# A change to a kernel

A Trainium2 kernel in Tile. Each change is traced through the code before it is run; then its result is given, and at the end why.

## The inputs

From the reference program:

~~~python
D_MODEL = 1024
BATCH = 1
SEQ = 512
DEPTH = 1
HEAD_DIM = 64
DSA_HEADS = 8
DIFF_HEADS = 4
DIFF_DIM = 64
IDX_HEADS = 8
IDX_DIM = 64
TOPK_MAX = 256
D_FF = 4 * D_MODEL
ROPE_THETA = 10000.0
EPS = 1e-6
Q_BLOCK = 128
NEG = -1e30
DSA_W = DSA_HEADS * HEAD_DIM
DIFF_W = DIFF_HEADS * 2 * DIFF_DIM
MIX_W = DSA_W + DIFF_W
IN_SIZES = (DSA_W, DSA_W, DSA_W,
            IDX_HEADS * IDX_DIM, IDX_DIM, IDX_HEADS,
            DIFF_W, DIFF_W, DIFF_W)
IN_COLS = int(sum(IN_SIZES))
SPLIT_POINTS = tuple(int(v) for v in np.cumsum(IN_SIZES)[:-1])
f32 = jnp.float32
N_HEADS_ATTN = 8
N_KV_HEADS = 2
HEAD_DIM_ATTN = 64
ATTN_GROUP = N_HEADS_ATTN // N_KV_HEADS
WINDOW = 128
ATTN_BLOCK = WINDOW
N_REL_BUCKETS = 32
REL_MAX_DISTANCE = 128
N_HEADS_MLSTM = 4
HEAD_DIM_MLSTM = 128
MLSTM_CHUNK = 64
CONV_WIDTH = 5
ATTN_Q_W = N_HEADS_ATTN * HEAD_DIM_ATTN
ATTN_KV_W = N_KV_HEADS * HEAD_DIM_ATTN
MLSTM_W = N_HEADS_MLSTM * HEAD_DIM_MLSTM
MLSTM_GATE_W = 2 * 2 * N_HEADS_MLSTM
def setup_inputs(seed=0):
    out = dict(first_inputs(seed))
    for name, value in second_inputs(seed + 1).items():
        if name != "x":
            out[name + "_2"] = value
    return out
def setup_inputs(seed=0):
    import zlib
    import numpy as np
    out = dict(_drawn_inputs(seed))
    spreads = {}
    factors = {'g_post_mix': 2.721,
     'g_pre_mlp': 2.857,
     'g_post_mlp': 2.903,
     'lambda_q1': 8.0,
     'norm1_g_2': 8.0,
     'attn_q_gain_2': 8.0,
     'attn_k_gain_2': 8.0,
     'attn_sink_2': 8.0,
     'rel_bias_table_2': 2.926,
     'mlstm_conv_b_2': 64.0,
     'mlstm_out_gain_2': 8.0,
     'merge_b_2': 8.0,
     'norm2_g_2': 4.714,
     'b_router_group_2': 5.27,
     'b_router_expert_2': 7.163}
    for name, (base, spread) in spreads.items():
        noise = np.random.default_rng([zlib.crc32(name.encode()), seed]).standard_normal(out[name].shape)
        drawn = base * np.exp(spread * noise) if base else spread * noise
        out[name] = __import__('jax').numpy.asarray(drawn.astype(out[name].dtype))
    for name, factor in factors.items():
        out[name] = (out[name] * factor).astype(out[name].dtype)
    return out
~~~

## The kernel

This version passes the check below. Parts that the changes do not touch are left out, as marked.

~~~python
import math
from contextlib import ExitStack
import numpy as np
import concourse.bass as bass
import concourse.tile as tile
from concourse import mybir
F32 = mybir.dt.float32
F32R = mybir.dt.float32r
BF16 = mybir.dt.bfloat16
I32 = mybir.dt.int32
U32 = mybir.dt.uint32
AF = mybir.ActivationFunctionType
ALU = mybir.AluOpType
AX = mybir.AxisListType
PSUM = bass.MemoryType.PSUM
DRAM = bass.MemoryType.DRAM
P = 128
S = 512
NT = S // P
D = 1024
KD = D // P
# ... lines 22 to 76 left out
def tile_kernel(tc, I, out, dbg=None, stop=None):
# ... lines 78 to 80 left out
    const = root.enter_context(tc.tile_pool(name="const", bufs=1))
    small = root.enter_context(tc.tile_pool(name="small", bufs=4))
    wpool = tc.alloc_tile_pool(name="wpool", bufs=1)
    apool = tc.alloc_tile_pool(name="apool", bufs=1)
    hpool = tc.alloc_tile_pool(name="hpool", bufs=1, side="right")
    PS = {"pool": None, "lay": None}
    ident = const.tile([P, 128], F32, name="ident")
# ... lines 88 to 93 left out
    def uid():
        ctr[0] += 1
        return ctr[0]
    def psum_layout(**lay):
# ... lines 98 to 100 left out
        if lay:
            PS["pool"] = tc.alloc_tile_pool(name=f"ps{uid()}", bufs=1, space=PSUM, reuse_waits="tile")
# ... lines 103 to 106 left out
        nc.tensor.matmul(ps, ah, bh, start=first, stop=False)
        nc.tensor.matmul(ps, ah, bl, start=False, stop=False)
        nc.tensor.matmul(ps, al, bh, start=False, stop=last)
    def split(hi, lo, src, scale=None, lo_eng=nc.vector):
        if scale is None:
            nc.scalar.activation(hi, src, AF.Copy)
            return lo_eng.tensor_tensor(lo, src, hi.bitcast(F32), op=ALU.subtract)
        nc.scalar.activation(hi, src, AF.Copy, scale=scale)
        return nc.vector.scalar_tensor_tensor(lo, src, scale, hi.bitcast(F32), op0=ALU.mult, op1=ALU.subtract)
    WK = 2
    NRAW, NWS = 3, 12
    wload, lo_engine = [None], [nc.vector]
# ... lines 119 to 126 left out
        pool, tag, bufs = to
# ... lines 128 to 135 left out
    def lin_tok(A, w2d, cols, evac, KT=KD, r0=0, W=None):
        n = sum(c[1] for c in cols)
        W = W or weights(w2d, r0, KT, cols)
# ... lines 139 to 149 left out
    def lin_T(A, w2d, cols, evac, KT=KD, halves=None, W=None):
        nf = sum(c[1] for c in cols) // P
        W = W or weights(w2d, 0, KT, cols)
        def blk(ps, f, c0, c1, ks=range(KT)):
# ... lines 154 to 160 left out
        if halves:
            pss = [bank(tag) for tag in halves]
# ... lines 163 to 187 left out
    def run(*gens):
        for g in gens:
            for _ in g:
                pass
# ... lines 192 to 195 left out
        live = [[g, n, 0] for g, n in gens]
# ... lines 197 to 210 left out
    def transpose4(src, nblk=4):
        ps = bank("t")
# ... lines 213 to 229 left out
    def norm_to_A(xt, grow, t):
# ... lines 231 to 235 left out
        ss = small.tile([P, 1], F32, tag="ss", name=f"ss{uid()}")
        nc.vector.tensor_tensor(ss, s2[:, 0:1], s2[:, 1:2], op=ALU.add)
        rs = rstd(ss, 1, 1.0 / D)
        for c in range(2):
            cl = slice(c * 512, (c + 1) * 512)
# ... lines 241 to 253 left out
        if dbg is not None and name in dbg:
# ... lines 255 to 260 left out
    hp = nrm.enter_context(tc.tile_pool(name="nrm1", bufs=1))
    gv = hpool.tile([P, D], F32, tag="h", bufs=2, name="gv")[0:KD, 0:P]
# ... lines 263 to 267 left out
    for t in range(NT):
        xt.append(hp.tile([P, D], F32, name=f"xt{t}"))
# ... lines 270 to 276 left out
    for t in range(NT):
        for half in range(2):
            ps = transpose4(xt[t][:, half * 512:(half + 1) * 512])
            for j in range(4):
                k = half * 4 + j
                split(Ah[:, k, t * P:(t + 1) * P], Al[:, k, t * P:(t + 1) * P], ps[:, j * P:(j + 1) * P],
                      scale=gx[:, k:k + 1])
    for t in range(NT):
        h = hpool.tile([P, D], F32, tag="h", bufs=2, name=f"h{uid()}")
        ss = small.tile([P, 1], F32, tag="ss", name=f"ss{uid()}")
# ... lines 287 to 293 left out
    ap1 = att.enter_context(tc.tile_pool(name="att1", bufs=1, reuse_waits="tile"))
# ... lines 295 to 324 left out
    apA = spa.enter_context(tc.tile_pool(name="sparse", bufs=1, reuse_waits="tile"))
# ... lines 326 to 335 left out
        nc.vector.tensor_tensor(dst, t1, t2, op=ALU.add)
# ... lines 337 to 342 left out
    def ev_idx0(t, ps):
# ... lines 344 to 349 left out
        def post():
            tp = transpose4(r[:, 256:384], 1)
            cl = slice(t * P, (t + 1) * P)
# ... lines 353 to 358 left out
    def ev_rope(dst):
        def ev(t, ps):
            r = a2("r")
            rope(r.rearrange("p (h d) -> p h d", d=64), ps, t, 8)
            def post():
                tp = transpose4(r)
# ... lines 365 to 398 left out
    def softmax_scores(q, k, b, mask, scale, accum=None):
        n = (b + 1) * P
        ps = bank("s")
# ... lines 402 to 410 left out
        ps = transpose4(p, b + 1)
# ... lines 412 to 414 left out
    def pipeline(items, *stages):
        st = {}
        for i in range(len(items) + len(stages) - 1):
# ... lines 418 to 420 left out
            yield
    mt = {}
    oaT = big(apA, "oaT")
    def a_qk(it, _):
# ... lines 425 to 431 left out
    def a_pv(it, pT):
# ... lines 433 to 439 left out
        if h % 4 == 3:
            rc = small.tile([P, 4], F32, tag="rc4", name=f"rca{uid()}")
# ... lines 442 to 446 left out
        if h == 7:
            ps = transpose4(mt["a"])
            nc.scalar.activation(oaT[:, :, b * P:(b + 1) * P], ps.rearrange("p (j t) -> p j t", t=P), AF.Copy)
# ... lines 450 to 452 left out
    def d_qk(it, _):
# ... lines 454 to 456 left out
        acc = small.tile([P, 2], F32, tag="acc", bufs=8, name=f"acc{uid()}")
        p = [softmax_scores(qdT[o:o + 64, h, b * P:(b + 1) * P], kdT[o:o + 64, h, :n], b, mask, 0.125,
                            acc[:, k:k + 1]) for k, o in enumerate((0, 64))]
        rc = small.tile([P, 2], F32, tag="rc", bufs=8, name=f"rc{uid()}")
        nc.vector.reciprocal(rc, acc)
        nc.vector.tensor_scalar(rc[:, 1:2], rc[:, 1:2], nlam, None, op0=ALU.mult)
        nc.scalar.activation(p[1][:, :n], p[1][:, :n], AF.Copy, scale=rc[:, 1:2])
        nc.vector.scalar_tensor_tensor(p[0][:, :n], p[0][:, :n], rc[:, 0:1], p[1][:, :n], op0=ALU.mult, op1=ALU.add)
        return p[0]
    def d_pv(it, pT):
# ... lines 467 to 475 left out
        ss = small.tile([P, 4], F32, tag="ss4", name=f"ssd{b}")
        m = a2("mt")
        for h in range(4):
            nc.scalar.activation(m[:, h * P:(h + 1) * P], o_ps[:, h * P:(h + 1) * P], AF.Square,
                                 accum_out=ss[:, h:h + 1])
        rs = rstd(ss, 4, 1.0 / 128)
# ... lines 482 to 484 left out
        ps = transpose4(m)
        split(mixh[:, 4:8, b * P:(b + 1) * P], mixl[:, 4:8, b * P:(b + 1) * P],
              ps.rearrange("p (j t) -> p j t", t=P))
        blocks[0] += 1
    y = yq.tile([P, NT, D], F32, tag="y", name="y")
    w_out = I["w_out"][0]
    w_up = I["w_up"][0]
    def out_a(c):
        return lin_tok(A, w_out, [(c * 512, 512)],
                       lambda t, ps: nc.scalar.activation(y[:, t, c * 512:(c + 1) * 512], ps, AF.Copy), KT=4)
    bh = lambda nh: [(b, h) for b in range(NT) for h in range(nh)]
    run(lin_tok(A, w_in, cols_i, ev_idx0, W=per_row(us)), lin_tok(A, w_in, [(O_QI + 256, 256)], ev_idx1),
        lin_tok(A, w_in, [(O_QA, 512)], ev_rope(qaT)))
    weave((chain(lin_tok(A, w_in, [(O_KA, 512)], ev_rope(kaT)),
                 lin_tok(A, w_in, [(O_VA, 512)], lambda t, ps: nc.scalar.activation(
                     va[:, t, :, 0:64], ps.rearrange("p (h d) -> p h d", d=64), AF.Copy, scale=rx[:, t:t + 1]))), 16),
          (chain(scores(), best(1)), 40))
    weave((chain(lin_tok(A, w_in, [(O_VD, 512)], lambda t, ps: nc.scalar.activation(
                     vd[:, t, :], ps, AF.Copy, scale=rx[:, t:t + 1])),
# ... lines 504 to 507 left out
    for c in range(4):
        split(mixh[:, c, :], mixl[:, c, :], oaT[:, c, :])
    spa.close()
    xp = tc.alloc_tile_pool(name="xp", bufs=1, side="right", reuse_waits="tile")
    x1 = xp.tile([P, NT, D], F32, name="x1")
    for t in range(NT):
        nc.sync.dma_start(x1[:, t, :], x_in[t * P:(t + 1) * P, :])
    nrm = ExitStack()
    hp = nrm.enter_context(tc.tile_pool(name="nrm2", bufs=1, side="right", reuse_waits="tile"))
    g_post = load_row(hp, I["g_post_mix"], D, bufs=1)
    g_pre2 = load_row(hp, I["g_pre_mlp"], D, tag="grow2", bufs=1)
    def add_normed(t, y0, y1, st, g, gn):
        ss = small.tile([P, 1], F32, tag="ss", name=f"ss{uid()}")
        nc.vector.tensor_tensor(ss, st[:, 0, t:t + 1], st[:, 1, t:t + 1], op=ALU.add)
        rs = rstd(ss, 1, 1.0 / D)
        for c, (src, dst) in enumerate((y0, y1)):
            cl = slice(c * 512, (c + 1) * 512)
            nc.vector.scalar_tensor_tensor(dst, src, rs, g[:, cl], op0=ALU.mult, op1=ALU.mult)
            eng = nc.vector if c else nc.gpsimd
            eng.tensor_tensor(x1[:, t, cl], x1[:, t, cl], dst, op=ALU.add)
        norm_to_A(x1[:, t, :], gn, t)
    up0 = []
    def out_d():
        st = small.tile([P, 2, NT], F32, tag="st", bufs=2, name="st_mix")
        W = [per_row([wunit(w_out, 512 + u * WK * P, [(c * 512, 512)], *([(hp, "wx", 4)] if c else []))
# ... lines 533 to 536 left out
        for t in range(NT):
            while blocks[0] <= t:
                yield
            for c in range(2):
                ps = bank("mm")
                for k in range(4):
                    mm3(ps, mixh[:, 4 + k, t * P:(t + 1) * P], mixl[:, 4 + k, t * P:(t + 1) * P],
                        W[c][k][0], W[c][k][1], k == 0, k == 3)
# ... lines 545 to 548 left out
                yield
# ... lines 550 to 565 left out
    yq.release()
    mlp = ExitStack()
    up = mlp.enter_context(tc.tile_pool(name="mlp", bufs=1, reuse_waits="tile"))
    hp = up
    uT = up.tile([P, DFF // P, S], F32, name="uT")
    y = up.tile([P, NT, 512], F32, name="y2")
    def ev_up(c):
        def ev(f, ps):
            u = uT[:, c * 4 + f, :]
            nc.scalar.activation(u, ps, AF.Relu)
            nc.vector.tensor_tensor(u, u, u, op=ALU.mult)
        return ev
    dram = root.enter_context(tc.tile_pool(name="dram", bufs=1, space=DRAM))
    y_d = dram.tile([2 * S, D], F32, name="y_d")
    def clear_y(pool):
        zero = pool.tile([P, D], F32, name=f"zero{uid()}")
        nc.gpsimd.memset(zero, 0.0)
        for t in range(NT):
# ... lines 584 to 592 stand in the diff
            psum_layout(mm=5, t=3)
        else:
            run(lin_T(A, w_up, [(c * 512, 512)], ev_up(c)))
    g_post = load_row(up, I["g_post_mlp"], D, bufs=1)
    g_pre2 = load_row(up, I["norm1_g_2"], D, tag="grow2", bufs=1)
    def split_u(s, t0, t1):
        k = s % 2 * 4
        split(Ah[:, k:k + 4, t0:t1], Al[:, k:k + 4, t0:t1], uT[:, s * 4:s * 4 + 4, t0:t1])
    def lin_down(c, evac):
        cols = [(c * 512, 512)]
        ns = DFF // 512
        pss = [bank("mm") for _ in range(NT)]
        def step(t, s, W):
            for k in range(4):
                j = s % 2 * 4 + k
                mm3(pss[t], Ah[:, j, t * P:(t + 1) * P], Al[:, j, t * P:(t + 1) * P], W[k][0], W[k][1],
                    s == 0 and k == 0, s == ns - 1 and k == 3)
        for s in range(ns - 2):
            W = weights(w_down, s * 512, 4, cols)
# ... lines 612 to 616 left out
            for t in range(NT):
                step(t, s, W)
        W = weights(w_down, (ns - 2) * 512, 8, cols)
        split_u(ns - 2, 0, S)
        split_u(ns - 1, 0, S)
        for t in range(NT):
            step(t, ns - 2, W[0:4])
            tick()
            step(t, ns - 1, W[4:8])
            tick()
            evac(t, pss[t])
    st = small.tile([P, 2, NT], F32, tag="st", bufs=2, name="st_mlp")
    def ev0(t, ps):
        j = up.tile([P, 512], F32, tag="y1t", bufs=2, name=f"jk{uid()}")
        nc.scalar.activation(j, ps, AF.Square, accum_out=st[:, 0, t:t + 1])
        nc.vector.tensor_copy(y[:, t, :], ps)
    def ev1(t, ps):
        y1 = up.tile([P, 512], F32, tag="y1t", bufs=2, name=f"y1t{uid()}")
        nc.scalar.activation(y1, ps, AF.Square, accum_out=st[:, 1, t:t + 1])
# ... lines 636 to 638 left out
    dump("x1", x1)
    x1_d = dram.tile([S, D], F32, name="x1_d")
    for t in range(NT):
        nc.sync.dma_start(x1_d[t * P:(t + 1) * P, :], x1[:, t, :])
# ... lines 643 to 658 left out
    tp2 = att.enter_context(tc.tile_pool(name="tmp2", bufs=1, reuse_waits="tile"))
    ap2 = att.enter_context(tc.tile_pool(name="att2", bufs=1, reuse_waits="tile"))
    def a2(nm):
        return tp2.tile([P, 512], F32, tag="a2", bufs=7, name=f"{nm}{uid()}")
    gq = tc.alloc_tile_pool(name="gq", bufs=1, side="right", reuse_waits="tile")
# ... lines 664 to 669 left out
    for i, nm in enumerate(("attn_q_gain_2", "attn_k_gain_2")):
        for k in range(2):
            nc.sync.dma_start(vrow[64 + i:65 + i, k * 64:(k + 1) * 64], I[nm])
    ps = bank("t")
    nc.tensor.transpose(ps[:, 0:74], vrow, ident[0:74, 0:74])
# ... lines 675 to 687 left out
    ps = bank("t")
# ... lines 689 to 703 left out
    gv = gq.tile([P, NT, 2, 65], F32, name="gv")
    nc.gpsimd.memset(gv[:, :, :, 64:65], 1.0)
    def ev_gq(t, ps):
        r = a2("gq")
        nc.scalar.activation(r, ps, AF.Square)
        ss = small.tile([P, 8], F32, tag="ss8", name=f"ss8{uid()}")
        nc.vector.tensor_reduce(ss, r.rearrange("p (h d) -> p h d", d=64), axis=AX.X, op=ALU.add)
        rs = rstd(ss, 8, 1.0 / 64)
        nc.vector.tensor_tensor(r.rearrange("p (h d) -> p h d", d=64), ps.rearrange("p (h d) -> p h d", d=64),
                                rs[:, :, None].to_broadcast([P, 8, 64]), op=ALU.mult)
        for i in range(2):
            stack_heads(gqs[:, i * 4:i * 4 + 4], tp2.tile([P, 4, P], F32R, tag="a2", bufs=7, name=f"hl{uid()}"),
                        r[:, i * 256:(i + 1) * 256], t, eye)
    def ev_gkv(t, ps):
        r = a2("gk")
        nc.scalar.activation(gv[:, t, :, 0:64], ps[:, 128:256].rearrange("p (h d) -> p h d", d=64), AF.Copy)
        nc.scalar.activation(r[:, 0:128], ps[:, 0:128], AF.Square)
        ss = small.tile([P, 8], F32, tag="ss8", name=f"ss8{uid()}")
        nc.vector.tensor_reduce(ss[:, 0:2], r[:, 0:128].rearrange("p (h d) -> p h d", d=64), axis=AX.X, op=ALU.add)
        rs = rstd(ss[:, 0:2], 2, 1.0 / 64)
# ... lines 724 to 727 left out
        def post():
            tp = transpose4(r, 2)
            cl = slice(t * P, (t + 1) * P)
            split(gkh[:, :, cl], gkl[:, :, cl], tp[:, 0:256].rearrange("p (j t) -> p j t", t=P),
                  scale=vecs[:, 65:66])
        later(post)
    run(lin_tok(A, w_in2, [(0, 512)], ev_gq))
    run(lin_tok(A, w_in2, [(512, 256)], ev_gkv))
# ... lines 736 to 779 left out
    nc.scalar.activation(fl(e_), fl(e_), AF.Exp, scale=-1.0)
# ... lines 781 to 798 left out
    B = [g32(f"B{i}") for i in range(4)]
# ... lines 800 to 862 left out
    def g_qk(it, _):
# ... lines 864 to 873 left out
        ps = bank("s")
# ... lines 875 to 881 left out
        nc.scalar.activation(sm[:, :w], sm[:, :w], AF.Exp, scale=-1.0, bias=nb)
        return sm, k0, k1, w
    def g_tr(it, r):
        sm, k0, k1, w = r
        tp = transpose4(sm, k1 - k0 + 1)
        pT = a2("gpT")
        if it[1] % 2:
            nc.vector.tensor_copy(pT[:, :w], tp[:, :w])
        else:
            nc.scalar.activation(pT[:, :w], tp[:, :w], AF.Copy)
        return pT, k0, k1
    def g_pv(it, r):
# ... lines 894 to 899 left out
        for kb in range(k0, k1 + 1):
            nc.tensor.matmul(o_ps[:, n, 0:65], pT[:, (kb - k0) * P:(kb - k0 + 1) * P], gv[:, kb, h // 4, :],
# ... lines 902 to 904 left out
        es = small.tile([P, NT], F32, tag="es", name=f"es{h}")
        nc.scalar.activation(es, gs["nb", h], AF.Exp, bias=sink[:, h:h + 1])
        rc = small.tile([P, NT], F32, tag="rc4", name=f"rcg{h}")
# ... lines 908 to 914 left out
        if h % 2 == 1:
            tp = transpose4(gs["mt"])
            nc.scalar.activation(yaT[:, h // 2, :], tp, AF.Copy)
    flush()
    weave((chain(lin_T(A, w_in2, [(768, 512)], ev_conv(mq, 0)),
                 lin_T(A, w_in2, [(1280, 512)], ev_conv(mk, 4)),
                 lin_tok(A, w_in2, [(1792, 512)], lambda t, ps: nc.scalar.activation(
                     mv[:, t, :, 0:128], ps.rearrange("p (h d) -> p h d", d=128), AF.Copy))), 24),
# ... lines 923 to 931 left out
    def m_weights(h, r):
        for d in range(2):
            rp = bank("t")
            for T in range(NT):
                k = T if d == 0 else NT - 1 - T
                nc.tensor.transpose(rp[:, T * P:(T + 1) * P], mu[:, d, k, h:h + 1].to_broadcast([P, P]), ident)
# ... lines 938 to 941 left out
            for Sb in range(NT):
                kS = Sb if d == 0 else NT - 1 - Sb
                for T in (range(Sb, NT) if d == 0 else range(Sb + 1)):
                    src = rd if T == Sb else rp
                    nc.scalar.activation(w[:, wo(d, Sb, T):wo(d, Sb, T) + P], src[:, T * P:(T + 1) * P], AF.Exp,
                                         scale=-1.0, bias=B[abs(T - Sb)][:, d, kS, h:h + 1])
            r.append(w)
            yield
    def m_scores(h, wt):
        for Sb in range(NT):
# ... lines 952 to 958 left out
            yield
    def m_values(h, wt):
        hh = a2("hh")
        ss = small.tile([P, NT], F32, tag="ss4", name=f"ssm{h}")
        mt = a2("mmt")
        for T in range(NT):
            num = bank("o").rearrange("p (d c) -> p d c", d=2)
            for d in range(2):
                srcs = list(range(T + 1)) if d == 0 else list(range(T, NT))
# ... lines 968 to 970 left out
            rc = small.tile([P, 2], F32, tag="rc", bufs=8, name=f"rcm{uid()}")
# ... lines 972 to 977 left out
            nc.scalar.activation(mt[:, T * P:(T + 1) * P], hT, AF.Square, accum_out=ss[:, T:T + 1])
            yield
        rs = rstd(ss, NT, 1.0 / 128)
# ... lines 981 to 983 left out
        tp = transpose4(mt)
        nc.scalar.activation(ymT[:, h, :], tp, AF.Copy)
    def mlstm():
        wts = [[] for _ in range(4)]
        yield from m_weights(0, wts[0])
        for h in range(4):
            yield from m_scores(h, wts[h])
            if h < 3:
                yield from m_weights(h + 1, wts[h + 1])
            yield from m_values(h, wts[h])
    gate_d = dram.tile([16, P, S], F32, name="gate_d")
    def ev_gate(q):
        def ev(f, ps):
            g = wtp.tile([P, S], F32, tag="gt", bufs=3, name=f"gt{q}{f}")
            nc.scalar.activation(g, ps, AF.Tanh, scale=0.5, bias=mb(q * 4 + f))
# ... lines 999 to 1012 left out
    xp = tc.alloc_tile_pool(name="xp2", bufs=1, side="right", reuse_waits="tile")
    x2 = xp.tile([P, NT, D], F32, name="x2")
    for t in range(NT):
        nc.sync.dma_start(x2[:, t, :], x1_d[t * P:(t + 1) * P, :])
# ... lines 1017 to 1025 left out
    yml = br.tile([P, 4, S], F32R, name="yml")
    split(yah, yal, yaT)
    split(ymh, yml, ymT)
    uh, ul = Ah, Al
    for c in range(2):
        g1 = gate[:, c * 4:c * 4 + 4, :]
        g2 = gate[:, 8 + c * 4:12 + c * 4, :]
        def ev_a(f, ps):
            nc.vector.scalar_tensor_tensor(g1[:, f, :], g1[:, f, :], 1.0, ps, op0=ALU.add, op1=ALU.mult)
        def ev_m(f, ps):
            nc.vector.scalar_tensor_tensor(g2[:, f, :], g2[:, f, :], 1.0, ps, op0=ALU.add, op1=ALU.mult)
            nc.vector.tensor_tensor(g1[:, f, :], g1[:, f, :], g2[:, f, :], op=ALU.add)
            split(uh[:, c * 4 + f, :], ul[:, c * 4 + f, :], g1[:, f, :], scale=0.5)
        run(lin_T((yah, yal), I["w_branch_attn_2"][0], [(c * 512, 512)], ev_a, KT=4))
        run(lin_T((ymh, yml), I["w_branch_mlstm_2"][0], [(c * 512, 512)], ev_m, KT=4))
    br.release()
    yp.release()
    NE = 32
# ... lines 1044 to 1050 stand in the diff
    rt1 = tc.alloc_tile_pool(name="rt1", bufs=1, reuse_waits="tile")
    wr = rt1.tile([P, KD, 36], F32, name="wr")
    nc.sync.dma_start(wr[:, :, 0:4], I["w_router_group_2"][0].rearrange("(k p) g -> p k g", p=P))
    nc.sync.dma_start(wr[:, :, 4:36], I["w_router_expert_2"][0].rearrange("(k p) g -> p k g", p=P))
    nc.vector.tensor_tensor(wr, wr, gcol[:, :, None].to_broadcast([P, KD, 36]), op=ALU.mult)
    rb = rt1.tile([P, 36], F32, name="rb")
    nc.sync.dma_start(rb[:, 0:4], row_bcast(I["b_router_group_2"], 0, 4))
    nc.sync.dma_start(rb[:, 4:36], row_bcast(I["b_router_expert_2"], 0, 32))
    g_n2 = load_row(rt1, I["norm2_g_2"], D, bufs=1)
    LG = rtp.tile([P, NT, 36], F32, name="LG")
    h_d = dram.tile([S, D], F32, name="h_d")
    s2 = rt1.tile([P, NT, 2], F32, name="s2")
    def ev_o(c):
        def ev(t, ps):
            xc = x2[:, t, c * 512:(c + 1) * 512]
            nc.vector.tensor_tensor(xc, xc, ps, op=ALU.add)
            nc.scalar.activation(ps, xc, AF.Square, accum_out=s2[:, t, c:c + 1])
            hT = rt1.tile([P, 4, P], F32, tag="hT", bufs=2, name=f"hT2_{t}{c}")
# ... lines 1069 to 1077 left out
            def post():
                tp = transpose4(xc)
                nc.scalar.activation(hT.rearrange("p j t -> p (j t)"), tp, AF.Copy)
# ... lines 1081 to 1084 left out
            ss = small.tile([P, 1], F32, tag="ss", name=f"ss{uid()}")
            nc.vector.tensor_tensor(ss, s2[:, t, 0:1], s2[:, t, 1:2], op=ALU.add)
            rs[t] = rstd(ss, 1, 1.0 / D)
            h = rt1.tile([P, D], F32, tag="h", bufs=2, name=f"h2_{t}")
            for c_ in range(2):
                cl = slice(c_ * 512, (c_ + 1) * 512)
                nc.vector.scalar_tensor_tensor(h[:, cl], x2[:, t, cl], rs[t], g_n2[:, cl], op0=ALU.mult, op1=ALU.mult)
            nc.gpsimd.dma_start(h_d[t * P:(t + 1) * P, :], h)
        return ev
    rs = {}
    run(lin_tok(A, I["w_out_2"][0], [(0, 512)], ev_o(0)))
    run(lin_tok(A, I["w_out_2"][0], [(512, 512)], ev_o(1)))
    flush()
    dump("x2", x2)
    if stop == "x2":
        for q in (rt1, apool, wpool, rawp, rtp, xp):
            q.release()
        psum_layout()
        root.close()
        return
    rt1.release()
    apool.release()
    wpool.release()
    mo = ExitStack()
# ... lines 1109 to 1115 stand in the diff
        pool, tag, bufs = (rawp, "near", NEAR) if q < NEAR else (mp, "far", RING - NEAR)
# ... lines 1117 to 1135 stand in the diff
    ready += [fetch(plan.pop(0)) for _ in range(RING - NEAR)]
    def unit():
        if not ready:
            ready.append(fetch(plan.pop(0)))
        return ready.pop(0)
    def rt(nm, shape, dt=F32):
        return rtp.tile([P] + list(shape), dt, name=nm)
    iota = rt("iota", [128])
    nc.sync.dma_start(iota, cst[:, C_IOTA:C_IOTA + 128])
    io64 = rt("io64", [128])
    nc.sync.dma_start(io64, cst[:, C_IO64:C_IO64 + 128])
    hp_ = rt("half", [1])
    nc.sync.dma_start(hp_, cst[:, C_HALF:C_HALF + 1])
    ltb = rt("ltb", [128], BF16)
    oneb = rt("oneb", [128], BF16)
    recw = rt("recw", [2 * NT, NE])
    ltf = recw.rearrange("p q e -> p (q e)")[:, 0:128]
    nc.sync.dma_start(ltf, cst[:, C_LT:C_LT + 128])
    nc.vector.tensor_copy(ltb, ltf)
    nc.vector.memset(oneb, 1.0)
    tokc = rt("tokc", [8])
    nc.sync.dma_start(tokc, cst[:, C_TOK:C_TOK + 8])
    g4 = LG[:, :, 0:4]
    gm = rt("gm", [NT])
    nc.vector.tensor_reduce(gm, g4, axis=AX.X, op=ALU.max)
    gmb = gm[:, :, None].to_broadcast([P, NT, 4])
    oh4 = rt("oh4", [NT, 4])
    nc.vector.tensor_tensor(oh4, g4, gmb, op=ALU.is_equal)
    nc.vector.scalar_tensor_tensor(oh4, oh4, -1000.0, iota[:, None, 0:4].to_broadcast([P, NT, 4]),
                                   op0=ALU.mult, op1=ALU.add)
    gix = rt("gix", [NT])
    nc.vector.tensor_reduce(gix, oh4, axis=AX.X, op=ALU.min)
    nc.vector.tensor_tensor(oh4, oh4, gix[:, :, None].to_broadcast([P, NT, 4]), op=ALU.is_equal)
    esel = rt("esel", [NT, 8, 4])
    nc.vector.tensor_tensor(esel, LG[:, :, 4:36].rearrange("p t (g j) -> p t j g", g=4),
                            oh4[:, :, None, :].to_broadcast([P, NT, 8, 4]), op=ALU.mult)
    ein = rt("ein", [NT, 8])
    nc.vector.tensor_reduce(ein, esel, axis=AX.X, op=ALU.add)
    v8 = rt("v8", [NT, 8])
    i8 = rt("i8", [NT, 8], U32)
# ... lines 1176 to 1178 left out
    eid = rt("eid", [NT, 2])
# ... lines 1180 to 1182 left out
    ohe = rt("ohe", [2 * NT, NE])
    nc.vector.tensor_tensor(ohe, iota[:, None, 0:NE].to_broadcast([P, 2 * NT, NE]),
                            eid.rearrange("p t j -> p (t j)")[:, :, None].to_broadcast([P, 2 * NT, NE]),
                            op=ALU.is_equal)
    ohs = rt("ohs", [NT, NE], BF16)
# ... lines 1188 to 1190 left out
    for t in range(NT + 1):
        dst = pps[:, t * NE:(t + 1) * NE]
        for u in range(t):
            nc.tensor.matmul(dst, oneb, ohs[:, u, :], start=u == 0, stop=t == NT and u == NT - 1)
        if t < NT:
            nc.tensor.matmul(dst, ltb, ohs[:, t, :], start=t == 0, stop=True)
    prod = recw
    for t in range(NT):
        nc.vector.tensor_tensor(prod[:, 2 * t:2 * t + 2, :], ohe[:, 2 * t:2 * t + 2, :],
                                pps[:, None, t * NE:(t + 1) * NE].to_broadcast([P, 2, NE]), op=ALU.mult)
    pj = rt("pj", [2 * NT])
    nc.vector.tensor_reduce(pj, prod, axis=AX.X, op=ALU.add)
    rec = rt("rec", [2 * NT, NE], F32R)
    nc.vector.tensor_tensor(rec, ohe, tokc[:, :, None].to_broadcast([P, 2 * NT, NE]), op=ALU.mult)
    wgt = rt("wgt", [NT, 2])
    cmaxi = rt("cmaxi", [1], I32)
    cnti = rt("cnti", [NE], I32)
    def weigh():
        nc.vector.tensor_copy(cnti, pps[:, NT * NE:(NT + 1) * NE])
        gex = rt("gex", [NT, 4])
        nc.vector.tensor_tensor(gex, g4, gmb, op=ALU.subtract)
        nc.scalar.activation(gex, gex, AF.Exp)
        pg = rt("pg", [NT])
        nc.vector.tensor_reduce(pg, gex, axis=AX.X, op=ALU.add)
        nc.vector.reciprocal(pg, pg)
        e2 = rt("e2", [NT])
        nc.vector.tensor_tensor(e2, v8[:, :, 1], v8[:, :, 0], op=ALU.subtract)
        nc.scalar.activation(e2, e2, AF.Exp)
        den = rt("den", [NT])
# ... lines 1220 to 1223 left out
        cmax = rt("cmax", [1])
        nc.vector.tensor_reduce(cmax, pps[:, NT * NE:(NT + 1) * NE], axis=AX.X, op=ALU.max)
        nc.vector.tensor_copy(cmaxi, cmax)
        nc.vector.tensor_tensor(recw, ohe, wgt.rearrange("p t j -> p (t j)")[:, :, None].to_broadcast(
            [P, 2 * NT, NE]), op=ALU.mult)
    def onehots(ohp, base, io):
        oh = []
        for q in range(2 * NT):
            oh.append(ohp[:, q, :])
            nc.vector.tensor_scalar(oh[q], io, float(base), pj[:, q:q + 1], op0=ALU.add, op1=ALU.is_equal)
        return oh
    def slot_rows(pool, ps, oh, nm):
        for q in range(2 * NT):
            nc.tensor.matmul(ps, oh[q], rec[:, q], start=q == 0, stop=q == 2 * NT - 1)
        orf = pool.tile([P, NE], F32, name=f"orf{nm}")
        nc.vector.tensor_scalar(orf, ps, 0.0, 100001.0, op0=ALU.is_equal, op1=ALU.mult)
        nc.vector.scalar_tensor_tensor(orf, ps, -1.0, orf, op0=ALU.add, op1=ALU.add)
        ori = pool.tile([P, NE], I32, name=f"ori{nm}")
        nc.vector.tensor_copy(ori, orf)
        tki = pool.tile([P, NE], I32, name=f"tki{nm}")
        last = nc.vector.tensor_scalar(tki, ori, 1, None, op0=ALU.arith_shift_right)
        return orf, ori, tki, last
    def slot_weights(pool, ps, oh, nm):
        wsl = pool.tile([P, NE], F32, name=f"wsl{nm}")
        for q in range(2 * NT):
            nc.tensor.matmul(ps, oh[q].bitcast(F32), recw[:, q], start=q == 0, stop=q == 2 * NT - 1)
        nc.vector.tensor_copy(wsl, ps)
        return wsl
# ... lines 1252 to 1258 stand in the diff
        orf, _, tki, _ = slot_rows(rtp, tps_[:, blk * NE:(blk + 1) * NE], oh, f"m{blk}")
        g_, last = by_halves(f"gi{blk}", tki)
        if blk == 0:
            routed = last
            tail_ = tc.issue_after(last.ins)
# ... lines 1264 to 1287 stand in the diff
    def tr_bank(nm):
        return tr_ps.tile([P, 512], F32, tag="tr", name=f"{nm}{uid()}")
    def expert_x(xs, blk=""):
        xv = xs.rearrange("s (p j) -> s j p", j=4)
        tp = tr_bank("xt")
        for j in range(4):
            nc.tensor.transpose(tp[:, j * P:(j + 1) * P], xv[:, j, :], ident)
# ... lines 1295 to 1317 stand in the diff
        for k in range(4):
# ... lines 1319 to 1357 stand in the diff
        with tc.issue_after(first.ins):
            for i in (1, 2):
                xsb.append(mp.tile([P, 512], F32, name=f"xs{i}"))
                nc.gpsimd.memset(xsb[i], 0.0)
                gather(xsb[i], gi_[0][:, seq[i]:seq[i] + 1])
            for i in range(2):
                nc.gpsimd.memset(x1b[i], 0.0)
# ... lines 1365 to 1427 stand in the diff
    ovs = ExitStack()
    op = ovs.enter_context(tc.tile_pool(name="ov", bufs=1, reuse_waits="tile"))
    ops = ovs.enter_context(tc.tile_pool(name="ov_ps", bufs=1, space=PSUM))
    tb_i = dram.tile([2, NE, P], I32, name="tb_i")
    tb_w = dram.tile([NE, P], F32, name="tb_w")
    def overflow(blk):
        tb = ops.tile([P, 512], F32, tag="tr", name=f"tb{blk}")
        oh = onehots(op.tile([P, 2 * NT, P], F32R, tag="ohp", name=f"ohp{blk}"), blk * P, iota)
        _, orr, tk, _ = slot_rows(op, tb[:, 0:NE], oh, f"o{blk}")
        ws_ = slot_weights(op, tb[:, NE:2 * NE], oh, f"o{blk}")
        nc.sync.dma_start(tb_i[0].rearrange("e p -> p e"), tk)
        nc.sync.dma_start(tb_i[1].rearrange("e p -> p e"), orr)
        nc.sync.dma_start(tb_w.rearrange("e p -> p e"), ws_)
        with tc.For_i(0, NE, 1) as i:
            idx = op.tile([P, 2], I32, tag="idx", name=f"idx{blk}")
            wv = op.tile([P, 1], F32, tag="wv", name=f"wv{blk}")
            for k in range(2):
                nc.sync.dma_start(idx[:, k:k + 1], tb_i[k][bass.ds(i, 1), :].rearrange("o p -> p o"))
            nc.sync.dma_start(wv, tb_w[bass.ds(i, 1), :].rearrange("o p -> p o"))
            xs = op.tile([P, D], F32, tag="xs", name=f"oxs{blk}")
            nc.vector.memset(xs, 0.0)
            gather(xs, idx[:, 0:1], h_d[:, :])
            xT = op.tile([P, KD, P], F32, tag="xT", name=f"oxT{blk}")
            xv = xs.rearrange("s (p j) -> s j p", j=KD)
            for half in range(2):
                tp = ops.tile([P, 512], F32, tag="tr", name=f"otp{blk}{half}")
                for j in range(4):
                    nc.tensor.transpose(tp[:, j * P:(j + 1) * P], xv[:, half * 4 + j, :], ident)
                nc.vector.tensor_copy(xT[:, half * 4:half * 4 + 4, :].rearrange("p j s -> p (j s)"), tp)
            gu = []
            for nm, w_ in (("g", wg_d), ("u", wu_d)):
                w = op.tile([P, KD, 512], F32, tag="w" + nm, name=f"ow{nm}{blk}")
                nc.sync.dma_start(w, w_[bass.ds(i, 1)].rearrange("o (p j) f -> p (o j) f", j=KD))
                ps = ops.tile([P, 512], F32, tag="p" + nm, name=f"op{nm}{blk}")
                for j in range(KD):
                    nc.tensor.matmul(ps, xT[:, j, :], w[:, j, :], start=j == 0, stop=j == KD - 1)
                gu.append(ps)
            a_ = op.tile([P, 512], F32, tag="act", name=f"oact{blk}")
            nc.scalar.activation(a_, gu[0], AF.Silu)
            nc.vector.tensor_tensor(a_, a_, gu[1], op=ALU.mult)
            tp = ops.tile([P, 512], F32, tag="tr", name=f"oat{blk}")
            av = a_.rearrange("s (p j) -> s j p", j=4)
            for j in range(4):
                nc.tensor.transpose(tp[:, j * P:(j + 1) * P], av[:, j, :], ident)
            aT = op.tile([P, 4, P], F32, tag="aT", name=f"oaT{blk}")
            nc.vector.tensor_copy(aT.rearrange("p j s -> p (j s)"), tp)
            w = op.tile([P, 4, D], F32, tag="wd", name=f"owd{blk}")
            nc.sync.dma_start(w, wd_d[bass.ds(i, 1)].rearrange("o (p j) d -> p (o j) d", j=4))
            ys = op.tile([P, D], F32, tag="ys", name=f"oys{blk}")
            for dh in range(2):
                ps = ops.tile([P, 512], F32, tag=f"py{dh}", name=f"opy{blk}{dh}")
                for j in range(4):
                    nc.tensor.matmul(ps, aT[:, j, :], w[:, j, dh * 512:(dh + 1) * 512], start=j == 0, stop=j == 3)
                nc.scalar.activation(ys[:, dh * 512:(dh + 1) * 512], ps, AF.Copy, scale=wv)
            scatter(ys, idx[:, 1:2], y_d[:, :])
    most = nc.values_load(cmaxi[0:1, 0:1], min_val=0, max_val=S)
    with tc.If(most > P):
        clear_y(op)
        overflow(1)
        with tc.If(most > 2 * P):
            overflow(2)
            with tc.If(most > 3 * P):
                overflow(3)
        for t in range(NT):
            yt = op.tile([P, 2048], F32, tag="yt", bufs=2, name=f"yt{uid()}")
            nc.sync.dma_start(yt, y_d[2 * t * P:2 * (t + 1) * P, :].rearrange("(p j) d -> p (j d)", j=2))
            for k in range(2):
                nc.vector.tensor_tensor(x2[:, t, :], x2[:, t, :], yt[:, k * D:(k + 1) * D], op=ALU.add)
            nc.sync.dma_start(out[0, t * P:(t + 1) * P, :], x2[:, t, :])
# ... lines 1497 to 1506 left out
def kernel(**inputs):
# ... lines 1508 to 1511 left out
    for name in _INS:
        a = np.ascontiguousarray(inputs[name])
        arrays[f"in_{name}_dram"] = a
        args[name] = nc.dram_tensor(f"in_{name}_dram", a.shape, mybir.dt.from_np(a.dtype), kind="ExternalInput").ap()
    c = constants()
    arrays["in_cst_dram"] = c
    args["cst"] = nc.dram_tensor("in_cst_dram", c.shape, F32, kind="ExternalInput").ap()
    out = nc.dram_tensor("out_0_dram", (1, S, D), F32, kind="ExternalOutput").ap()
# ... lines 1520 to 1523 left out
~~~

## The check

Each version is built for the chip and then run in the instruction-level simulator with its race detector on. The run must end, and the outputs must be finite and agree with the reference within bounds. A version can fail by a data race, a semaphore race, a deadlock, NaN or inf, wrong values, a read of memory that it has not written, or a refusal by the build. The simulator fills memory that was never written with NaN and refuses most reads of bytes that still belong to an earlier tile. Tile gives a tile its slot at its first write; tiles of one tag take their slots in the order in which the code first writes them, while other ready work may be reordered; a deadlock over slots is found when the kernel is built. The race detector takes semaphore waits and drains, with what follows from them, as order. Queue order serves between TensorE's matmuls and transposes, except in the row-tile case below; on another engine it does not order a compute instruction's write after an earlier compute instruction's read, whatever the distance. It also counts as data races, when nothing orders them, two engines on one PSUM bank and 32-partition quadrant, reads included; two matmuls from different row tiles of one tiling mode into one bank and quadrant; and two Pool instructions in which different Q7 cores both read or both write the same 16 partitions, the cores being counted from each operand's start partition. A wait on an engine's compute instruction covers its earlier compute instructions. Most reads of SBUF or PSUM bytes last written under another tensor's name are refused, padding included.

## Change 1, to the kernel above

~~~diff
--- before.py
+++ after.py
@@ -584,9 +584,6 @@
             nc.sync.dma_start(y_d[2 * t * P:2 * (t + 1) * P, :].rearrange("(p j) d -> p j d", j=2),
                               zero[:, None, :].to_broadcast([P, 2, D]))
     for c in range(DFF // 512):
-        if c == 4:
-            with tc.issue_after(wload[0].ins):
-                clear_y(up)
         if c == 0:
             run(lin_T(A, w_up, [(0, 512)], ev_up(0), halves="ssoo", W=per_row(up0)))
             flush()
@@ -1044,7 +1041,6 @@
     SLOTS = 64
     NEAR = 4
     RING = 9
-    DIRECT = 2
     rtp = tc.alloc_tile_pool(name="rt", bufs=1, side="right", reuse_waits="tile")
     rawp = tc.alloc_tile_pool(name="rawp", bufs=1, side="right", reuse_waits="tile")
     psum_layout(mm=4, t=3, s=1)
@@ -1109,7 +1105,6 @@
     mp = mo.enter_context(tc.tile_pool(name="moe", bufs=1, reuse_waits="tile"))
     wg_d, wu_d, wd_d = I["w_expert_gate_2"][0], I["w_expert_up_2"][0], I["w_expert_down_2"][0]
     nf = [0]
-    loads = []
     def fetch(srcs):
         q = nf[0] % RING
         nf[0] += 1
@@ -1117,19 +1112,18 @@
         raw = pool.tile([P, 4096], F32, tag=tag, bufs=bufs, name=f"mr{uid()}")
         for i, src in enumerate(srcs):
             dst = raw[:, i * 2048:(i + 1) * 2048]
-            loads.append(nc.sync.dma_start(dst if len(src.shape) == 2 else dst.rearrange("p (c d) -> p c d", c=2), src))
+            nc.sync.dma_start(dst if len(src.shape) == 2 else dst.rearrange("p (c d) -> p c d", c=2), src)
         return raw
     def src_gu(e, h):
         return [w_[e].rearrange("(h p j) f -> h p (j f)", h=2, j=4)[h] for w_ in (wg_d, wu_d)]
     def src_d(e):
         return [wd_d[e].rearrange("(h c p) d -> h p c d", h=2, c=2)[h] for h in range(2)]
-    seq = list(range(NE))[::-1]
+    seq = [(e + NE // 2) % NE for e in range(NE)]
     plan = []
     for i in range(NE + 1):
-        if i < NE:
-            plan += [src_gu(seq[i], 0), src_gu(seq[i], 1)]
-        if i:
-            plan.append(src_d(seq[i - 1]))
+        gu_ = [src_gu(seq[i], 0), src_gu(seq[i], 1)] if i < NE else []
+        dn_ = [src_d(seq[i - 1])] if i else []
+        plan += dn_ + gu_ if i == NE - 1 else gu_ + dn_
     ready = [fetch(plan.pop(0)) for _ in range(NEAR)]
     xsb = [mp.tile([P, 512], F32, name="xs0")]
     nc.gpsimd.memset(xsb[0], 0.0)
@@ -1252,7 +1246,7 @@
     def by_halves(nm, rows):
         r = rt(nm, [NE], I32)
         return r, nc.vector.tensor_scalar(r, rows, 2.0, hp_[:, 0:1], op0=ALU.mult, op1=ALU.add)
-    gi_, si_, wsl, tkf = [], [], [], []
+    gi_, wsl, tok = [], [], []
     tps_ = bank("t")
     for blk in range(2):
         oh = onehots(mp.tile([P, 2 * NT, P], F32R, tag="ohp", bufs=1, name=f"ohp{blk}"), blk * SLOTS, io64)
@@ -1264,24 +1258,27 @@
             tail_.__enter__()
             weigh()
         gi_.append(g_)
-        tkf.append(tki)
-        si_.append(by_halves(f"si{blk}", orf)[0])
+        tok.append(rt(f"tok{blk}", [NE]))
+        nc.vector.tensor_copy(tok[blk], tki)
         wsl.append(slot_weights(rtp, tps_[:, (2 + blk) * NE:(3 + blk) * NE], oh, f"m{blk}"))
+    io512 = rt("io512", [S])
+    for t in range(NT):
+        nc.vector.tensor_scalar(io512[:, t * P:(t + 1) * P], iota, float(t * P), None, op0=ALU.add)
     tail_.__exit__(None, None, None)
     psum_layout()
     ps_moe = ExitStack()
     gu_ps = ps_moe.enter_context(tc.tile_pool(name="gu_ps", bufs=2, space=PSUM))
-    yy_ps = ps_moe.enter_context(tc.tile_pool(name="yy_ps", bufs=2, space=PSUM))
-    b1_ps = ps_moe.enter_context(tc.tile_pool(name="b1_ps", bufs=2, space=PSUM))
+    yy_ps = ps_moe.enter_context(tc.tile_pool(name="yy_ps", bufs=1, space=PSUM))
+    b1_ps = ps_moe.enter_context(tc.tile_pool(name="b1_ps", bufs=1, space=PSUM))
     tr_ps = ps_moe.enter_context(tc.tile_pool(name="tr_ps", bufs=2, space=PSUM))
+    dr_ps = ps_moe.enter_context(tc.tile_pool(name="dr_ps", bufs=2, space=PSUM))
     h_h = h_d.rearrange("s (h d) -> (s h) d", h=2)
-    y_h = y_d.rearrange("s (h d) -> (s h) d", h=2)
     def gather(xs, idx, src=h_h):
         n = src.shape[0]
         return nc.gpsimd.indirect_dma_start(out=xs, out_offset=None, in_=src,
                                      in_offset=bass.IndirectOffsetOnAxis(ap=idx, axis=0),
                                      bounds_check=n - 1, oob_is_err=False)
-    def scatter(ys, idx, dst=y_h):
+    def scatter(ys, idx, dst):
         n = dst.shape[0]
         nc.gpsimd.indirect_dma_start(out=dst, out_offset=bass.IndirectOffsetOnAxis(ap=idx, axis=0),
                                      in_=ys, in_offset=None, bounds_check=n - 1, oob_is_err=False)
@@ -1295,23 +1292,41 @@
         xT = mp.tile([P, 4, P], F32, tag=f"xT{blk}", bufs=1 if blk else 2, name=f"xT{blk}{uid()}")
         nc.vector.tensor_copy(xT.rearrange("p j s -> p (j s)"), tp)
         return xT
-    def gu_half(ps, xT, W, h, q):
+    def gu_half(ps, xT, W, h, q, between=None):
         wv = W.rearrange("p (w j f) -> p w j f", w=2, j=4)
         for j in range(4):
             for c in range(4):
                 nc.tensor.matmul(ps[c * 32:(c + 1) * 32, 0:256].rearrange("s (w f) -> s w f", w=2),
                                  xT[:, j, h * 64 + q * 32:h * 64 + (q + 1) * 32], wv[:, :, j, c * P:(c + 1) * P],
                                  start=h == 0 and j == 0, stop=h == 1 and j == 3)
+            if between and j % 2:
+                next(between, None)
+    def gu_half64(ps, xT, W, h):
+        wv = W.rearrange("p (w j f) -> p w j f", w=2, j=4)
+        for j in range(4):
+            for c in range(2):
+                nc.tensor.matmul(ps[c * 64:(c + 1) * 64, :].rearrange("s (w f) -> s w f", w=2),
+                                 xT[:, j, h * 64:(h + 1) * 64], wv[:, :, j, c * 256:(c + 1) * 256],
+                                 start=h == 0 and j == 0, stop=h == 1 and j == 3)
     def expert_act(a_, ps):
-        nc.scalar.activation(a_, ps[:, 0:P], AF.Silu)
-        nc.vector.tensor_tensor(a_, a_, ps[:, P:2 * P], op=ALU.mult)
-    def expert_aT(acts, blk=""):
+        n = a_.shape[-1]
+        nc.scalar.activation(a_, ps[:, 0:n], AF.Silu)
+        nc.vector.tensor_tensor(a_, a_, ps[:, n:2 * n], op=ALU.mult)
+    def expert_aT(acts):
         tp = tr_bank("at")
         for q in range(2):
             nc.tensor.transpose(tp[:, q * P:(q + 1) * P], acts[q], ident)
-        aT = mp.tile([P, 4, 64], F32, tag=f"aT{blk}", bufs=1 if blk else 2, name=f"aT{blk}{uid()}")
-        nc.scalar.activation(aT.rearrange("p c (q s) -> p c q s", q=2),
-                             tp[:, 0:256].rearrange("p (q c s) -> p c q s", q=2, c=4), AF.Copy)
+        aT = mp.tile([P, 4, 64], F32, tag="aT", bufs=1, name=f"aT{uid()}")
+        nc.scalar.activation(aT.rearrange("p k (q s) -> p k q s", q=2),
+                             tp[:, 0:256].rearrange("p (q k s) -> p k q s", q=2, k=4), AF.Copy)
+        return aT
+    def expert_aT64(a_):
+        tp = tr_bank("at")
+        for b in range(2):
+            nc.tensor.transpose(tp[:, b * P:(b + 1) * P], a_[:, b * P:(b + 1) * P], ident)
+        aT = mp.tile([P, 4, 64], F32, tag="aT1", bufs=1, name=f"aT1{uid()}")
+        nc.scalar.activation(aT.rearrange("p (c b) s -> p b c s", b=2),
+                             tp[:, 0:256].rearrange("p (b c s) -> p b c s", b=2, c=2), AF.Copy)
         return aT
     def expert_down(ps, aT, W):
         wv = W.rearrange("p (k d) -> p k d", k=4)
@@ -1319,39 +1334,29 @@
             for c in range(2):
                 nc.tensor.matmul(ps[c * 64:(c + 1) * 64, :], aT[:, k, :], wv[:, k, c * 512:(c + 1) * 512],
                                  start=k == 0, stop=k == 3)
-    direct, own = [], []
-    def owners(e):
-        o = owned[:, len(own) * S:(len(own) + 1) * S]
-        tf = small.tile([P, 1], F32, tag="ss", name=f"tkf{e}")
-        nc.vector.tensor_copy(tf, tkf[0][:, e:e + 1])
+    owned = mp.tile([P, 2, S], F32R, tag="ohp", bufs=1, name="owned")
+    def expert_y(e, ps, blk):
+        own = owned[:, blk, :]
+        nc.vector.tensor_scalar(own, io512, tok[blk][:, e:e + 1], None, op0=ALU.is_equal)
+        w_ = wsl[blk][:, e:e + 1]
+        yh = mp.tile([P, 512], F32R, tag="yh", bufs=2, name=f"yh{uid()}")
+        yl = mp.tile([P, 512], F32R, tag="yl", bufs=2, name=f"yl{uid()}")
+        split(yh, yl, ps, scale=w_)
+        return own, yh, yl
+    def add_y(y_, last=False):
+        own, yh, yl = y_
         for t in range(NT):
-            nc.vector.tensor_scalar(o[:, t * P:(t + 1) * P], iota, float(t * P), tf, op0=ALU.add, op1=ALU.is_equal)
-        own.append(o)
-    def expert_y(e, ps, blk, to_y_d):
-        ys = mp.tile([P, 512], F32, tag="ys", bufs=4, name=f"ys{uid()}")
-        nc.scalar.activation(ys, ps, AF.Copy, scale=wsl[blk][:, e:e + 1])
-        if to_y_d:
-            scatter(ys, si_[blk][:, e:e + 1])
-        else:
-            direct.append(ys)
-    def add_y(t):
-        yt = rawp.tile([P, 4096], F32, tag="near", bufs=NEAR, name=f"yt{uid()}")[:, 0:2048]
-        with tc.issue_after(loads[-1].ins):
-            nc.sync.dma_start(yt, y_d[2 * t * P:2 * (t + 1) * P, :].rearrange("(p j) d -> p (j d)", j=2))
-        for cl, eng in ((slice(0, 640), nc.vector), (slice(640, D), nc.gpsimd)):
-            for k in range(2):
-                eng.tensor_tensor(x2[:, t, cl], x2[:, t, cl], yt[:, k * D:(k + 1) * D][:, cl], op=ALU.add)
-    def add_direct(t):
-        pss = [tr_bank("dr") for _ in range(2)]
-        for i in range(DIRECT):
+            pss = [dr_ps.tile([P, 512], F32, tag="dr", name=f"dr{uid()}") for _ in range(2)]
+            for k, part in enumerate((yh, yl)):
+                for h in range(2):
+                    hs = slice(h * 64, (h + 1) * 64)
+                    nc.tensor.matmul(pss[h], own[hs, t * P:(t + 1) * P], part[hs, :], start=k == 0, stop=k == 1)
             for h in range(2):
-                hs = slice(h * 64, (h + 1) * 64)
-                nc.tensor.matmul(pss[h], own[i][hs, t * P:(t + 1) * P], direct[i][hs, :],
-                                 start=i == 0, stop=i == DIRECT - 1)
-        for h in range(2):
-            cl = slice(h * 512, (h + 1) * 512)
-            nc.vector.tensor_tensor(x2[:, t, cl], x2[:, t, cl], pss[h], op=ALU.add)
-        nc.sync.dma_start(out[0, t * P:(t + 1) * P, :], x2[:, t, :])
+                cl = slice(h * 512, (h + 1) * 512)
+                nc.vector.tensor_tensor(x2[:, t, cl], x2[:, t, cl], pss[h], op=ALU.add)
+            if last:
+                nc.sync.dma_start(out[0, t * P:(t + 1) * P, :], x2[:, t, :])
+            yield
     x1b = [mp.tile([P, 512], F32, name=f"xb{i}") for i in range(2)]
     with tc.issue_after(routed.ins):
         first = gather(xsb[0], gi_[0][:, seq[0]:seq[0] + 1])
@@ -1365,63 +1370,62 @@
                 gather(x1b[i], gi_[1][:, seq[i]:seq[i] + 1])
         xT = expert_x(xsb[0])
     gather(xsb[0], gi_[0][:, seq[3]:seq[3] + 1])
-    acts = [[mp.tile([P, P], F32, name=f"act{q}{i}") for q in range(4)] for i in range(2)]
+    acts = [[mp.tile([P, P], F32, name=f"act{q}{i}") for q in range(2)] for i in range(2)]
+    act1 = [mp.tile([P, 256], F32, name=f"actm{i}") for i in range(2)]
     for a_ in acts:
-        for q in (1, 2, 3):
-            nc.gpsimd.memset(a_[q], 0.0)
-    cnt = {}
+        nc.gpsimd.memset(a_[1], 0.0)
+    cnt, ys = {}, {}
+    def down(j):
+        W = unit()
+        ps = yy_ps.tile([P, 512], F32, tag="yy", name=f"yy{j}")
+        expert_down(ps, aT, W)
+        ys[j] = expert_y(seq[j], ps, 0)
+        with tc.If(cnt[j] > SLOTS):
+            aT1 = expert_aT64(act1[j % 2])
+            ps1 = b1_ps.tile([P, 512], F32, tag="b1", name=f"yv{j}")
+            expert_down(ps1, aT1, W)
+            run(add_y(expert_y(seq[j], ps1, 1)))
     for i in range(NE + 1):
-        e = seq[i] if i < NE else None
-        f = seq[i - 1] if i else None
-        if i < NE:
-            cnt[i] = nc.values_load(cnti[0:1, e:e + 1], min_val=0, max_val=S)
-            W = [unit()]
-            ps = gu_ps.tile([P, 512], F32, tag="gu", name=f"gu{e}")
-            gu_half(ps, xT, W[0], 0, 0)
-        if i:
-            aT = expert_aT(acts[(i - 1) % 2][0:2])
-        if i < NE:
-            x0 = xT
-            if i + 1 < NE:
-                xT = expert_x(xsb[(i + 1) % 3])
-                if i + 4 <= NE - 1:
-                    gather(xsb[(i + 1) % 3], gi_[0][:, seq[i + 4]:seq[i + 4] + 1])
-            W.append(unit())
-            gu_half(ps, x0, W[1], 1, 0)
-            a_ = acts[i % 2]
-            expert_act(a_[0], ps)
-            def more(x_, q):
-                ps1 = b1_ps.tile([P, 512], F32, tag="b1", name=f"g{q}v{e}")
-                for h in range(2):
-                    gu_half(ps1, x_, W[h], h, q % 2)
-                expert_act(a_[q], ps1)
-            with tc.If(cnt[i] > 32):
-                more(x0, 1)
-                with tc.If(cnt[i] > SLOTS):
-                    x1 = expert_x(x1b[i % 2], "1")
-                    more(x1, 2)
-                    with tc.If(cnt[i] > 96):
-                        more(x1, 3)
-            if i + 2 < NE:
-                gather(x1b[i % 2], gi_[1][:, seq[i + 2]:seq[i + 2] + 1])
-        if i:
-            W = unit()
-            ps = yy_ps.tile([P, 512], F32, tag="yy", name=f"yy{f}")
-            expert_down(ps, aT, W)
-            expert_y(f, ps, 0, i - 1 < NE - DIRECT)
-            with tc.If(cnt[i - 1] > SLOTS):
-                aT1 = expert_aT(acts[(i - 1) % 2][2:4], "1")
-                ps1 = b1_ps.tile([P, 512], F32, tag="b1", name=f"yv{f}")
-                expert_down(ps1, aT1, W)
-                expert_y(f, ps1, 1, True)
-        if i == NE - DIRECT - 1:
-            owned = mp.tile([P, DIRECT * S], F32, tag="ohp", bufs=1, name="owned")
-            for k in range(NE - DIRECT, NE):
-                owners(seq[k])
-    for t in range(NT):
-        add_y(t)
-    for t in range(NT):
-        add_direct(t)
+        if i >= NE - 1:
+            run(add_y(ys.pop(i - 2)))
+            aT = expert_aT(acts[(i - 1) % 2])
+            down(i - 1)
+        if i == NE:
+            break
+        e = seq[i]
+        cnt[i] = nc.values_load(cnti[0:1, e:e + 1], min_val=0, max_val=S)
+        adds = add_y(ys.pop(i - 2)) if 1 < i < NE - 1 else iter(())
+        W = [unit()]
+        a_ = acts[i % 2]
+        ps = gu_ps.tile([P, 512], F32, tag="gu", name=f"gu{e}")
+        gu_half(ps, xT, W[0], 0, 0, adds)
+        ps1 = b1_ps.tile([P, 512], F32, tag="b1", name=f"gv{e}")
+        with tc.If(cnt[i] > 32):
+            gu_half(ps1, xT, W[0], 0, 1)
+        if 0 < i < NE - 1:
+            aT = expert_aT(acts[(i - 1) % 2])
+        x0 = xT
+        if i + 1 < NE:
+            xT = expert_x(xsb[(i + 1) % 3])
+            if i + 4 <= NE - 1:
+                gather(xsb[(i + 1) % 3], gi_[0][:, seq[i + 4]:seq[i + 4] + 1])
+        W.append(unit())
+        gu_half(ps, x0, W[1], 1, 0, adds)
+        expert_act(a_[0], ps)
+        with tc.If(cnt[i] > 32):
+            gu_half(ps1, x0, W[1], 1, 1)
+            expert_act(a_[1], ps1)
+        with tc.If(cnt[i] > SLOTS):
+            x1 = expert_x(x1b[i % 2], "1")
+            ps2 = b1_ps.tile([P, 512], F32, tag="b1", name=f"gw{e}")
+            for h in range(2):
+                gu_half64(ps2, x1, W[h], h)
+            expert_act(act1[i % 2], ps2)
+        if i + 2 < NE:
+            gather(x1b[i % 2], gi_[1][:, seq[i + 2]:seq[i + 2] + 1])
+        if 0 < i < NE - 1:
+            down(i - 1)
+    run(add_y(ys.pop(NE - 1), last=True))
     mo.close()
     rawp.release()
     ps_moe.close()
~~~

### Trace

1. The hunks in order.
 - MLP loop: the early `clear_y(up)` goes (zero tile, writes to `y_d`).
 - `DIRECT` and `loads` go; `fetch` keeps its DMA.
 - `seq` becomes 16..31, 0..15; `plan` puts the down load first at i = 31.
 - Routing: `si_`, `tkf` go; `tok[blk]` (F32 [P,32]) and `io512` [P,512] are new in `rtp`.
 - PSUM pools: gu 2, yy 1, b1 1, tr 2, dr 2.
 - `scatter` loses its default destination.
 - `gu_half` takes a generator; `gu_half64`, `expert_aT64` and a wider `expert_act` are new.
 - `expert_y`/`add_y`: one-hot matmuls into `dr` banks, added to `x2`; tags `ohp`, `yh`, `yl`.
 - `acts` shrinks to two per parity; `act1` [P,256] is new.
 - Main loop is rewritten around `down`, `ys`, `adds`.

2. PSUM count. 2 + 1 + 1 + 2 + 2 = 8 tiles of [P,512] fp32, 2 KiB each, which is exactly the 8 banks the Trainium skill gives per partition. `psum_layout()` precedes them as before. It fits.

3. Load order against use. `plan`: i=0 gives g0,g1; i=1..30 give g0,g1,d(i-1); i=31 gives d30,g0,g1; i=32 gives d31. The loop at i=1 calls `unit()` for W[0], W[1], then in `down(0)`. At i=31 the leading branch calls `down(30)` before both gate units. At i=32 `down(31)` then break. 64 + 32 = 96 units, popped in the same order.

4. Does every `add_y` run completely before its buffers are rewritten? `gu_half` advances at `if between and j % 2`, so at j=1 and j=3; two calls give four `next`. The generator has four bodies, each before its `yield`, so all four t blocks are emitted by the end of the second call.
 - i=0, 1: `iter(())`, and `next(between, None)` is harmless.
 - i=2: pops 0, written at i=1 by `down(0)`; `down(1)` comes after.
 - i=15: pops 13, then `down(14)`.
 - i=30: pops 28, then `down(29)`.
 - i=31: `run` pops 29, `down(30)`. i=32: pops 30, `down(31)`. After the loop 31 with `last=True`.
 Each expert is added exactly once, and `owned[:, 0]` is rewritten only after the earlier reads were issued, so Tile records that WAR.

5. Slots of `yh`/`yl`, bufs=2. In `down(j)` the pair for j takes one slot and lives to the next trip. Inside the If a second pair is made and consumed by `run(add_y(...))`. The pair for j-1 was read before `down(j)`. At most two are live, and first writes follow code order. No cycle.

6. Tag `b1`, one buffer: within trip i the order is gv_i (write, later read by `expert_act(a_[1], ps1)`), then gw_i, then yv of i-1. Is gv still live when gw is first written? Its last reader sits in the preceding If, so it is released by then. gv_i is written and read under the same test `cnt[i] > 32`, so an untaken path neither writes nor reads it. `yy` and `aT`, one buffer each, are written and consumed within one `down`. Closed.

7. Row tiles. `own[hs, ...]` with `part[hs, :]` has K=64 at partitions 0 and 64, two row tiles. The Trainium skill warns that different row tiles must not write one bank at once. Here h=0 goes to `pss[0]` and h=1 to `pss[1]`, two live tiles and so two banks. If a slot is next used by the other h, its first write waits for the DVE add that read it, and that add waited for the old matmuls. No collision.

8. Accumulation groups. Does a `dr` matmul between `gu` matmuls clear gu's bits? The zero region is one bank by written quadrants; `dr` and `gu` are separate banks. `gu_half64` starts at h=0,j=0 for c=0 (partitions 0-63) and c=1 (64-127), disjoint quadrants. Each `dr` group is start at k=0, stop at k=1. Correct.

9. Index check of the 64-wide path. `ps2[c*64+s, w*256+f']` holds f = c*256+f'. `expert_act` takes n=256: columns 0:256 and 256:512. The transpose of block b puts `a_[c*64+s, b*128+p]` at `tp[p, b*128+c*64+s]`; the copy sends it to k = 2c+b, and f = (2c+b)*128+p. `src_d` loads f = h*256+c*128+p to k = 2h+c. They agree. The 32-wide copy only renames c to k.

10. Values. `yy` rows c*64+s hold D half c. `tok` repeats slots over both partition halves, since `io64` also fed `by_halves`. Empty slots: `orf` = 100001 - 1 = 100000, shifted to 50000, outside 0..511, so `own` is zero; `wsl` is zero there too. Stale `acts[1]` rows are finite and `memset` at first. `act1` has all 128 x 256 elements written before each read. Block 1 slots get tokens only when the count exceeds 64, the test used. Nothing drops.

11. Precision and legality. `split` writes hi and lo as F32R, with `lo = src*scale - hi`; the one-hot is F32R, as in `onehots`. Both matmul operands share the dtype. `scalar_tensor_tensor` has one PSUM input, within the skill's limit of one; `x2 + pss[h]` too. ACT and DVE both read `ps` in `split` and `expert_act`; DVE needs ACT's output first, so they do not overlap in the bank. `tok` is copied int32 to F32 before serving as scalar.

12. First writers. `io512` is written in four 128 slices from `iota`, all before `expert_y`. `owned` takes tag `ohp` (1024 fp32, same as `ohp1`) at its first write, after the slot matmuls. `xsb`, `x1b` are memset and gathered; trip i refills `xsb[(i+1)%3]` after `expert_x` read it, WAR tracked.

13. Removed `y_d` clear. Does anyone read `y_d` uncleared? The overflow branch starts with `clear_y(op)`, then scatters with an explicit `y_d[:, :]`, then reads; the routine path never touches `y_d`. `scatter` has no caller left without `dst`.

14. Space per partition. `mp`: out go `ys` 8 KiB, `acts` 4, `aT` 3, total 15; in come `yh`+`yl` 8, `acts` 2, `act1` 2, `aT`+`aT1` 2, total 14. `rtp` grows by about 2 KiB for `io512`; `tok` replaces `si`. The net is about +1 KiB, and the total cannot be formed from the printed lines.

15. Weighing. No fault followed from the steps. The riskiest new access is the single `owned` buffer reused per expert under interleaved `add_y`; the four `next` calls before `down(i-1)` close it. What remains is the small growth of `rtp` and Ifs that share a PSUM tile. The forecast is that it passes.

Verdict before the run: it passes the check (chance of passing: 82 in 100).

### Result

The version passed the check. It also gave the right result on a Trainium2 chip.

## Why change 1 passed

A near version deadlocked:

~~~text
DeadlockException: Deadlock detected!
Tile mr1766_10424 (needed by I-10425, InstDMACopy from kernel.py::1115) is waiting for a slot of tag 'near' of pool 'rawp' (bufs=4); all of that tag's slots are held by mr1693_9534, mr1694_9537, mr1695_9540, mr1696_9543.
Tile act10_9788 (needed by I-9888, BassTileConditionalBlock from kernel.py::1419) is waiting for a slot of tag 'act10' (without tag= or offset=, a tile's tag is its name) of pool 'moe' (bufs=1); all of that tag's slots are held by act10_9785.
[cut]
~~~

From that version to this one:

~~~diff
--- before.py
+++ after.py
@@ -1317,5 +1317,5 @@
         for q in range(2):
             nc.tensor.transpose(tp[:, q * P:(q + 1) * P], acts[q], ident)
-        aT = mp.tile([P, 4, 64], F32, tag="aT", bufs=2, name=f"aT{uid()}")
+        aT = mp.tile([P, 4, 64], F32, tag="aT", bufs=1, name=f"aT{uid()}")
         nc.scalar.activation(aT.rearrange("p k (q s) -> p k q s", q=2),
                              tp[:, 0:256].rearrange("p (q k s) -> p k q s", q=2, k=4), AF.Copy)
@@ -1372,5 +1372,5 @@
     gather(xsb[0], gi_[0][:, seq[3]:seq[3] + 1])
     acts = [[mp.tile([P, P], F32, name=f"act{q}{i}") for q in range(2)] for i in range(2)]
-    act1 = [mp.tile([P, 256], F32, name=f"act1{i}") for i in range(2)]
+    act1 = [mp.tile([P, 256], F32, name=f"actm{i}") for i in range(2)]
     for a_ in acts:
         nc.gpsimd.memset(a_[1], 0.0)
@@ -1387,7 +1387,6 @@
             run(add_y(expert_y(seq[j], ps1, 1)))
     for i in range(NE + 1):
-        if i == NE:
+        if i >= NE - 1:
             run(add_y(ys.pop(i - 2)))
-        if i >= NE - 1:
             aT = expert_aT(acts[(i - 1) % 2])
             down(i - 1)
@@ -1396,5 +1395,5 @@
         e = seq[i]
         cnt[i] = nc.values_load(cnti[0:1, e:e + 1], min_val=0, max_val=S)
-        adds = add_y(ys.pop(i - 2)) if i > 1 else iter(())
+        adds = add_y(ys.pop(i - 2)) if 1 < i < NE - 1 else iter(())
         W = [unit()]
         a_ = acts[i % 2]
~~~

The easiest break was tag naming. A tile without `tag=` or `offset=` takes its name as its tag, and `moe` has `bufs=1`. `acts` uses `f"act{q}{i}"`, giving act00, act10, act01, act11. The near version named `act1` with `f"act1{i}"`, giving act10 and act11 again. The message says this directly: act10_9788 waits for tag 'act10', held by act10_9785. The ids fit creation order: three apart, as act10, act01, act11, act10 are created. `acts` tiles are used on every trip, so the first is not released when the second is first written inside the conditional block I-9888. The 'near' line is likely a consequence: its four holders are likely the first four loads, two of which that block still reads as `W[h]`. The passing `f"actm{i}"` gives the two tiles tags of their own.

The near version also ran `down(i - 1)` at i = 31 before the add for position 29 of `seq`. `expert_y` would then rewrite `owned[:, 0]` and take a second `yh` pair, with a third needed inside the If. No run isolates this; the printed message does not name it. `if i >= NE - 1: run(add_y(ys.pop(i - 2)))` keeps it right. The deciding rule, the name as default tag, is in the message.

The trace in hindsight. The forecast was right. Steps 4 and 5 decided the order of adds and the two live pairs, which the last two edits protect. The trace did not test the default tags of `act1` against `acts`, the risk that the near version's message names. Step 6, "`yy` and `aT`, one buffer each, are written and consumed within one `down`": `aT` is written by `expert_aT` before `down` is called; only its reads are inside. Step 10, "since `io64` also fed `by_halves`": `io64` feeds `onehots`, whose output gives `tki`; `by_halves` takes `rows` and `hp_`. Both conclusions hold. Step 6's order within a trip, gv then gw then yv of i-1, also fails at i = 31, where `down(30)` comes before gv; there yv is read inside its own If before gv is written, so the single `b1` buffer still suffices. Step 14's total rests on left-out tiles; the pass settles its space doubt, and step 15's doubt about Ifs sharing a PSUM tile.

To carry over. When a change adds tiles without `tag=` to a pool with `bufs=1`, expand every f-string name against the names already in that pool. When it defers work on a shared buffer, check the last trips separately.
